# A change to a kernel

A Trainium2 kernel in raw Bass. Each change is traced through the code before it is run; then its result is given, and at the end why.

## The inputs

From the reference program:

~~~python
D_MODEL = 1024
BATCH = 1
SEQ = 1024
DEPTH = 2
DEC_BATCH = 1
DEC_SEQ = 32
PAST_LEN = 256
CHUNK = 64
HEAD_DIM = 64
SWA_HEADS = 8
SWA_KV_HEADS = 2
SWA_GROUP = SWA_HEADS // SWA_KV_HEADS
WINDOW = 128
WIN_CHUNKS = WINDOW // CHUNK
FOX_HEADS = 8
FOX_QBLK = 128
D_FF = 4 * D_MODEL
ROPE_THETA = 10000.0
EPS = 1e-6
SCALE = HEAD_DIM ** -0.5
W_QS = SWA_HEADS * HEAD_DIM
W_KS = SWA_KV_HEADS * HEAD_DIM
W_QF = FOX_HEADS * HEAD_DIM
SPLITS = tuple(np.cumsum([W_QS, W_KS, W_KS, W_QF, W_QF, W_QF]).tolist())
N_IN = SPLITS[-1] + FOX_HEADS
MIX_WIDTH = W_QS + W_QF
kernel_name = "hymba_swa_sink_fox_stream_step"
_drawn_inputs = setup_inputs
def setup_inputs(seed: int = 0) -> dict:
    key = jax.random.key(seed)
    ks = jax.random.split(key, 24)
    f32 = jnp.float32
    keep = min(WINDOW, PAST_LEN)
    nrm = lambda k, shape, s=1.0: (jax.random.normal(k, shape, f32) * s).astype(f32)
    return {
        "x_prompt": nrm(ks[0], (BATCH, SEQ, D_MODEL)),
        "x_sample": nrm(ks[1], (DEC_BATCH, DEC_SEQ, D_MODEL)),
        "c_prompt": nrm(ks[2], (BATCH, D_MODEL)),
        "c_sample": nrm(ks[3], (DEC_BATCH, D_MODEL)),
        "cache_swa_k": nrm(ks[4], (DEPTH, DEC_BATCH, keep, SWA_KV_HEADS, HEAD_DIM)),
        "cache_swa_v": nrm(ks[5], (DEPTH, DEC_BATCH, keep, SWA_KV_HEADS, HEAD_DIM)),
        "cache_fox_k": nrm(ks[6], (DEPTH, DEC_BATCH, PAST_LEN, FOX_HEADS, HEAD_DIM)),
        "cache_fox_v": nrm(ks[7], (DEPTH, DEC_BATCH, PAST_LEN, FOX_HEADS, HEAD_DIM)),
        "cache_fox_logf": jax.nn.log_sigmoid(nrm(ks[8], (DEPTH, DEC_BATCH, PAST_LEN, FOX_HEADS)) + 2.0),
        "w_in": nrm(ks[9], (DEPTH, D_MODEL, N_IN), D_MODEL ** -0.5),
        "b_forget": 2.0 + nrm(ks[10], (DEPTH, FOX_HEADS), 0.5),
        "sinks": nrm(ks[11], (DEPTH, SWA_HEADS), 0.5),
        "w_out": nrm(ks[12], (DEPTH, MIX_WIDTH, D_MODEL), MIX_WIDTH ** -0.5),
        "w_up": nrm(ks[13], (DEPTH, D_MODEL, D_FF), D_MODEL ** -0.5),
        "w_down": nrm(ks[14], (DEPTH, D_FF, D_MODEL), D_FF ** -0.5),
        "w_ada": nrm(ks[15], (DEPTH, D_MODEL, 6 * D_MODEL), D_MODEL ** -0.5),
        "b_ada": nrm(ks[16], (DEPTH, 6 * D_MODEL), 0.01),
        "g_pre_mix": 1.0 + nrm(ks[17], (DEPTH, D_MODEL), 0.05),
        "g_post_mix": 1.0 + nrm(ks[18], (DEPTH, D_MODEL), 0.05),
        "g_pre_mlp": 1.0 + nrm(ks[19], (DEPTH, D_MODEL), 0.05),
        "g_post_mlp": 1.0 + nrm(ks[20], (DEPTH, D_MODEL), 0.05),
    }
def setup_inputs(seed=0):
    import zlib
    import numpy as np
    out = dict(_drawn_inputs(seed))
    spreads = {}
    factors = {'sinks': 8.0, 'b_ada': 2.828}
    for name, (base, spread) in spreads.items():
        noise = np.random.default_rng([zlib.crc32(name.encode()), seed]).standard_normal(out[name].shape)
        drawn = base * np.exp(spread * noise) if base else spread * noise
        out[name] = __import__('jax').numpy.asarray(drawn.astype(out[name].dtype))
    for name, factor in factors.items():
        out[name] = (out[name] * factor).astype(out[name].dtype)
    return out
~~~

## The kernel

This version passes the check below. Parts that the changes do not touch are left out, as marked.

~~~python
from contextlib import ExitStack
import numpy as np
import concourse.bass as bass
from concourse import mybir
ALU = mybir.AluOpType
ACT = mybir.ActivationFunctionType
AX = mybir.AxisListType
F32 = mybir.dt.float32
F32R = mybir.dt.float32r
BF16 = mybir.dt.bfloat16
P = 128
D = 1024
KT = D // P
SEQ, NEW = 1024, 32
TOK = SEQ + NEW
NCH = 3
CH = TOK // NCH
TT = SEQ // P
# ... lines 19 to 21 left out
HD = 64
NH_S, NKV, NH_F = 8, 2, 8
PAST, WIN = 256, 128
N_IN = 2312
SCALE = HD ** -0.5
EPS = 1e-6
NEG = -1e30
C_QS, C_KS, C_QF, C_KF, C_VF = 0, 512, 768, 1280, 1792
D_FF = 4 * D
HG = 4
# ... lines 32 to 35 left out
N_TM, N_FM, N_WO, N_MLP = 5, 4, 4, 4
# ... lines 37 to 39 left out
TM_COLS = [(C_KS, 256), (C_QS, 256), (C_QS + 256, 256), (C_VF, 256), (C_VF + 256, 264)]
SLOTW = KT * 264
FOX_ORDER = [6, 7, 4, 5, 2, 3, 0, 1]
# ... lines 43 to 49 left out
def build(nc, a):
    ctx = ExitStack()
    with ctx:
# ... lines 53 to 57 left out
        FM = KT * TOK * 4
        hh = at("hh", [P, KT, TOK], F32R, 0)
        hl = at("hl", [P, KT, TOK], F32R, FM)
# ... lines 61 to 75 left out
        qf = at("qf", [P, 4, TOK], F32, o + 25728)
        kf = at("kf", [P, 4, TOK], F32, o + 42624)
        vf = at("vf", [P, TT + 1, 512], F32, o + 59520)
# ... lines 79 to 90 left out
        pbuf = [at(f"pbuf{i}", [P, SEQ], F32, sz + i * 4096) for i in range(2)]
# ... lines 92 to 98 left out
        fvh = at("fvh", [P, TT, 192], F32R, o)
        fvl = at("fvl", [P, TT, 192], F32R, o + 6144)
        q1 = [at("q1a", [P, SEQ], F32R, o + 12288), at("q1b", [P, SEQ], F32R, dz)]
        q2 = [at("q2a", [P, SEQ], F32R, o + 16384), at("q2b", [P, SEQ], F32R, dz + 4096)]
        k1 = [at("k1a", [P, SEQ], F32R, o + 20480), at("k1b", [P, SEQ], F32R, dz + 8192)]
        k2 = [at("k2a", [P, SEQ], F32R, dz + 12288), at("k2b", [P, SEQ], F32R, dz + 16384)]
        pth = [at(f"pth{i}", [P, 8 - 2 * i, 256], F32R, dz + 20480 + i * 16384) for i in range(2)]
        ptl = [at(f"ptl{i}", [P, 8 - 2 * i, 256], F32R, dz + 28672 + i * 14336) for i in range(2)]
# ... lines 107 to 127 left out
        ident = small("ident", [P, P], F32)
        onesd = small("onesd", [P, P], F32)
        tri = small("tri", [P, P], F32)
        cb = small("cb", [P, 512], BF16)
        identb = cb[:, 0:P]
        causb = cb[:, P:2 * P]
        winb = cb[:, 2 * P:4 * P]
        zerob = small("zerob", [P, P], BF16)
# ... lines 136 to 153 left out
        st = small("st", [P, 4, 20], F32)
# ... lines 155 to 160 left out
        ps = nc.alloc_psum_tensor("ps", [P, 8, 512], F32)
        xd = nc.dram_tensor("x_kept", [P, KT, TOK], F32, kind="Internal").ap()
        fd = nc.dram_tensor("f_rows", [NH_F, 2, SEQ], F32, kind="Internal").ap()
        S = {}
        def sm(name):
            if name not in S:
                S[name] = sem(name)
            return S[name]
# ... lines 169 to 205 left out
        NBT = [1 if FOX_ORDER[e % 8] < 4 else 2 for e in range(16)]
        BT = [sum(NBT[:e]) for e in range(17)]
        block = ctx.enter_context(nc.Block())
        @block.sync
        def _(sp):
# ... lines 211 to 224 left out
            with sp.Fori(0, DEPTH) as l:
# ... lines 226 to 250 left out
                for n in range(N_TM + N_FM):
                    c0, w = TM_COLS[n] if n < N_TM else ((C_QF, 256), (C_QF + 256, 256), (C_KF, 256), (C_KF + 256, 256))[n - N_TM]
# ... lines 253 to 261 left out
                sp.dma_start(a["p_fox_v"][l1, :, :].rearrange("l (i p) n -> p (l i) n", p=P), vf[:, 0:TT, :]).then_inc(sm("out_v"), 16)
                sp.dma_start(a["s_fox_v"][l1, :, :].rearrange("l p n -> (l p) n"), vf[NEWP:P, TT, :]).then_inc(sm("out_v"), 16)
# ... lines 264 to 278 left out
                        sp.dma_start(a["s_fox_k"][l1, :, :].rearrange("l p n -> (l p) n"), ko[i % 2][NEWP:P, :]).then_inc(sm(f"ko_out{i % 2}"), 16)
                sp.wait_ge(sm("f_lo"), 2 * (l + 1))
                sp.dma_start(fd, frow[:, :, :].bitcast(F32)).then_inc(sm("f_kept"), 16)
                for b in range(2, 16):
# ... lines 283 to 294 stand in the diff
                    sp.dma_start(t[:, :, :], c_[l1, :, :].rearrange("l (c p) n -> p (l c) n", p=P)).then_inc(sm("cache_in"), 16)
                for d in range(2):
                    sp.dma_start(cks[:, :, d, :], a["cache_swa_k"][l1, :, :].rearrange("l p (g e) -> (l p) g e", g=NKV)).then_inc(sm("cache_in"), 16)
                sp.dma_start(cvs[:, :], a["cache_swa_v"][l1, :, :].rearrange("l p n -> (l p) n")).then_inc(sm("cache_in"), 16)
                wait_apart(sp, ("const_in", 64), ("fo_lo", (l + 1) * 8))
# ... lines 300 to 307 left out
                def load_mlp(m, b):
                    if b < 2:
                        src = a["w_up"][l1, :, bass.ds((m * 2 + b) * 256, 256)].rearrange("l (k p) n -> p (l k) n", p=P)
                    else:
                        src = a["w_down"][l1, bass.ds(m * HG * P, HG * P), (b - 2) * 512:(b - 1) * 512].rearrange("l (k p) n -> p (l k) n", p=P)
                    load_w(l, W_MLP0 + b, src, l * NW + W_MLP0 + m * 4 + b)
# ... lines 314 to 366 left out
        def _(act):
            def copy(out, in_, **kw):
                return act.activation(out, in_, ACT.Copy, **kw)
# ... lines 370 to 415 left out
            with act.Fori(0, DEPTH) as l:
# ... lines 417 to 429 left out
                for q, it in enumerate(PJ):
                    if it[0] == "t":
# ... lines 432 to 443 left out
                        if u < 3:
# ... lines 445 to 447 left out
                            src = ps[:, 4 + nr % 2, 0:n_ * P].rearrange("p (t n) -> p t n", t=n_)[:, :, w0:w1]
# ... lines 449 to 484 left out
                def k_hi(g):
                    r = slice(64 * g, 64 * g + 64)
                    copy(sk1[g][0:64, :], ks[r, 0:SEQ]).then_inc(sm("sk_hi"), 1)
                    copy(sk1[g][64:128, :], ks[r, 0:SEQ]).then_inc(sm("sk_hi"), 1)
                def v_hi(g):
# ... lines 490 to 492 left out
                    src = vs[:, 0:TT, None, 64 * g:64 * g + 64].broadcast_to([P, TT, 2, 64])
                    copy(dst, src).then_inc(sm("sv_hi"), 1)
                def q_hi(w):
                    g, i = w // 8, w % 8
                    if w >= 2:
                        act.wait_ge(sm("s_mm"), l * 16 + w - 1)
                    for d in range(2):
                        r = slice(64 * d, 64 * d + 64)
                        copy(sq1[w % 2][r, d:4:2, :], qs[r, 2 * g:2 * g + 2, i * P:(i + 1) * P], scale=SCALE).then_inc(sm("sq_hi"), 1)
                def expo(w):
                    W = P if w % 8 == 0 else 256
                    s4 = st[:, w % 4, :]
                    act.wait_ge(sm("s_mn"), l * 16 + w + 1)
                    if w >= 2:
                        act.wait_ge(sm("st_mm"), l * 16 + w - 1)
                    else:
                        act.wait_ge(sm("f_kept"), (l + 1) * 16)
                    for x in range(4):
                        ins = act.activation(pbuf[w % 2][:, x * W:(x + 1) * W],
                                             ps[:, 2 * (w % 2) + x // 2, (x % 2) * 256:(x % 2) * 256 + W], ACT.Exp,
                                             bias=s4[:, 4 + x:5 + x], accum_out=s4[:, 8 + x:9 + x])
                    ins.then_inc(sm("s_exp"), 1)
                    act.wait_ge(sm("s_smx"), l * 16 + w + 1)
                    act.activation(s4[:, 12:16], s4[:, 12:16], ACT.Exp).then_inc(sm("s_es"), 1)
                def pt_hi(w):
                    nk = 1 if w % 8 == 0 else 2
                    act.wait_ge(sm("st_mm"), l * 16 + w + 1)
                    if w >= 2:
                        act.wait_ge(sm("so_mm"), l * 16 + w - 1)
                    copy(spth[w % 2][:, 0:nk, :, :],
                         ps[:, 4:4 + nk, :].rearrange("p k (h n) -> p k h n", h=4)).then_inc(sm("st_hi"), 1)
                def o_hi(w):
                    g, i = w // 8, w % 8
                    act.wait_ge(sm("so_mm"), l * 16 + w + 1)
                    copy(hh[:, 2 * g:2 * g + 2, i * P:(i + 1) * P],
# ... lines 528 to 542 stand in the diff
                        k_hi(1)
                    if w == 8:
# ... lines 545 to 601 stand in the diff
                    copy(kft[:, :, c * P:(c + 1) * P], ps[:, c, :].rearrange("p (t n) -> p t n", t=4))
                copy(kft[:, :, PAST:], kf[:, :, SEQ:TOK])
                copy(kst[:, :, 0:WIN], ps[:, 2, 0:256].rearrange("p (g n) -> p g n", g=2))
                for g in range(2):
                    for d in range(2):
                        copy(kst[64 * d:64 * d + 64, g, WIN:], ks_new[64 * g:64 * g + 64, :])
                copy(fs[:, :], ps[0:NH_F, 3, 0:PAST + NEW])
                copy(fsn[:, :], ps[0:NH_F, 3, 0:PAST + NEW], scale=-1.0).then_inc(sm("ck_ev"), 1)
                copy(aqs[:, 0:4, :], qs_new[:, :, :], scale=SCALE).then_inc(sm("aq_ok"), 1)
                copy(aqs[:, 4:8, :], qf[:, :, SEQ:TOK], scale=SCALE).then_inc(sm("aq_ok"), 1)
                for w in range(4):
                    W = WIN + NEW if w < 2 else PAST + NEW
                    s4 = st[:, w, :]
# ... lines 615 to 617 left out
                    act.activation(ap[:, 0:W], ps[:, w % 2, 0:W], ACT.Exp, bias=s4[:, 1:2], accum_out=s4[:, 2:3]).then_inc(sm("a_exp"), 1)
                    if w < 2:
                        act.wait_ge(sm("a_smx"), l * 2 + w + 1)
                        act.activation(s4[:, 3:4], s4[:, 3:4], ACT.Exp).then_inc(sm("a_es"), 1)
# ... lines 622 to 626 left out
                    if w % 2:
                        act.wait_ge(sm("ao_mm"), l * 4 + w + 1)
                        t0 = 0 if w < 2 else 4
                        copy(hh[:, t0:t0 + 4, SEQ:TOK], ps[:, 3, 0:P].rearrange("p (t n) -> p t n", t=4)).then_inc(sm("ao_hi"), 1)
                    if w < 2:
                        split_hi(l, W_WO0 + w)
                for r in range(2):
                    for q in range(12):
# ... lines 635 to 638 left out
                        copy(y[:, r * 4 + b * 2 + j, c * CH:(c + 1) * CH], ps[:, q % 4, 0:CH]).then_inc(sm("y_ev"), 1)
# ... lines 640 to 701 left out
        def _(dve):
# ... lines 703 to 754 left out
            with dve.Fori(0, DEPTH) as l:
# ... lines 756 to 780 left out
                for q, it in enumerate(PJ):
# ... lines 782 to 788 left out
                    if u < 3:
                        nh = 2 if u == 0 else 4
                        src = ps[:, b, 0:nh * HD].rearrange("p (h s f) -> p h s f", h=nh, s=2)
                        t1 = rt1[:, 0:nh * HD].rearrange("p (h s f) -> p h s f", h=nh, s=2)
# ... lines 793 to 839 left out
                def v_lo(g):
                    dve.wait_ge(sm("sv_hi"), l * 2 + g + 1)
                    half = lambda t: t[:, :, :].rearrange("p t (a n) -> p t a n", n=64)[:, :, 0:3:2, :]
                    dve.tensor_tensor(half(svl), vs[:, 0:TT, None, 64 * g:64 * g + 64].broadcast_to([P, TT, 2, 64]),
                                      half(svh).bitcast(F32), ALU.subtract).then_inc(sm("sv_lo"), 1)
                def q_lo(w):
                    g, i = w // 8, w % 8
                    for d in range(2):
                        r, ro_ = slice(64 * d, 64 * d + 64), slice(64 - 64 * d, 128 - 64 * d)
                        dve.wait_ge(sm("sq_hi"), l * 32 + 2 * w + d + 1)
                        ins = dve.scalar_tensor_tensor(out=sq1[w % 2][ro_, d:4:2, :], in0=qs[r, 2 * g:2 * g + 2, i * P:(i + 1) * P], scalar=SCALE,
                                                       in1=sq1[w % 2][r, d:4:2, :].bitcast(F32), op0=ALU.mult, op1=ALU.subtract)
                    ins.then_inc(sm("sq_lo"), 1)
                def row_max(w):
                    g = w // 8
                    W = P if w % 8 == 0 else 256
                    s4 = st[:, w % 4, :]
                    b = 2 * (w % 2)
                    dve.wait_ge(sm("s_mm"), l * 16 + w + 1)
                    dve.tensor_reduce(s4[:, 0:4], ps[:, b:b + 2, :].rearrange("p b (h n) -> p (b h) n", h=2)[:, :, 0:W], AX.X, ALU.max,
                                      negate=True).then_inc(sm("s_nm"), 1)
                    dve.wait_ge(sm("s_nm"), l * 16 + w + 1)
                    dve.tensor_tensor(s4[:, 4:8], s4[:, 0:4], nsnk[:, 4 * g:4 * g + 4], ALU.min).then_inc(sm("s_mn"), 1)
                    dve.wait_ge(sm("s_mn"), l * 16 + w + 1)
                    dve.tensor_tensor(s4[:, 12:16], s4[:, 4:8], snk[:, 4 * g:4 * g + 4], ALU.add).then_inc(sm("s_smx"), 1)
                def normalize(w):
                    W = P if w % 8 == 0 else 256
                    s4 = st[:, w % 4, :]
                    dve.wait_ge(sm("s_exp"), l * 16 + w + 1)
                    dve.wait_ge(sm("s_es"), l * 16 + w + 1)
                    dve.tensor_tensor(s4[:, 16:20], s4[:, 8:12], s4[:, 12:16], ALU.add).then_inc(sm("s_den"), 1)
                    dve.wait_ge(sm("s_den"), l * 16 + w + 1)
                    dve.reciprocal(s4[:, 16:20], s4[:, 16:20]).then_inc(sm("s_rd"), 1)
                    dve.wait_ge(sm("s_rd"), l * 16 + w + 1)
                    pv = pbuf[w % 2][:, 0:4 * W].rearrange("p (h n) -> p h n", h=4)
                    dve.tensor_tensor(pv, pv, s4[:, 16:20][:, :, None].broadcast_to([P, 4, W]), ALU.mult).then_inc(sm("s_norm"), 1)
                def pt_lo(w):
                    nk = 1 if w % 8 == 0 else 2
                    dve.wait_ge(sm("st_hi"), l * 16 + w + 1)
                    dve.tensor_tensor(sptl[w % 2][:, 0:nk, :, :].rearrange("p k h n -> p k (h n)"), ps[:, 4:4 + nk, :],
                                      spth[w % 2][:, 0:nk, :, :].rearrange("p k h n -> p k (h n)").bitcast(F32), ALU.subtract).then_inc(sm("st_lo"), 1)
                def o_lo(w):
                    g, i = w // 8, w % 8
                    dve.wait_ge(sm("so_hi"), l * 16 + w + 1)
                    j = 2 * (N_ADA1 + w)
                    dve.tensor_tensor(mod[:, j:j + 2, :], ps[:, 6 + w % 2, 256:260].rearrange("p (j s) -> p j s", s=2),
                                      vt[:, j:j + 2][:, :, None].broadcast_to([P, 2, 2]), ALU.add).then_inc(sm("ada_ev"), 1)
                    dve.tensor_tensor(hl[:, 2 * g:2 * g + 2, i * P:(i + 1) * P], ps[:, 6 + w % 2, 0:256].rearrange("p (t n) -> p t n", t=2),
# ... lines 888 to 904 stand in the diff
                        k_lo(1)
                    if w == 8:
# ... lines 907 to 969 stand in the diff
                    dve.wait_ge(sm("a_mm"), l * 4 + w + 1)
                    if w < 2:
                        dve.tensor_reduce(s4[:, 0:1], ps[:, w % 2, 0:W], AX.X, ALU.max, negate=True).then_inc(sm("a_nm"), 1)
                        dve.wait_ge(sm("a_nm"), l * 2 + w + 1)
                        dve.tensor_tensor(s4[:, 1:2], s4[:, 0:1], ssnk[:, 1, w:w + 1], ALU.min).then_inc(sm("a_mn"), 1)
                        dve.wait_ge(sm("a_mn"), l * 4 + w + 1)
                        dve.tensor_tensor(s4[:, 3:4], s4[:, 1:2], ssnk[:, 0, w:w + 1], ALU.add).then_inc(sm("a_smx"), 1)
                        dve.wait_ge(sm("a_es"), l * 2 + w + 1)
                        dve.wait_ge(sm("a_exp"), l * 4 + w + 1)
                        dve.tensor_tensor(s4[:, 4:5], s4[:, 2:3], s4[:, 3:4], ALU.add).then_inc(sm("a_den"), 1)
                        dve.wait_ge(sm("a_den"), l * 2 + w + 1)
                        dve.reciprocal(s4[:, 5:6], s4[:, 4:5]).then_inc(sm("a_rd"), 1)
                    else:
                        dve.tensor_reduce(s4[:, 1:2], ps[:, w % 2, 0:W], AX.X, ALU.max, negate=True).then_inc(sm("a_mn"), 1)
                        dve.wait_ge(sm("a_exp"), l * 4 + w + 1)
                        dve.reciprocal(s4[:, 5:6], s4[:, 2:3]).then_inc(sm("a_rd"), 1)
                    dve.wait_ge(sm("a_rd"), l * 4 + w + 1)
                    dve.tensor_scalar(ap[:, 0:W], ap[:, 0:W], s4[:, 5:6], None, ALU.mult).then_inc(sm("a_norm"), 1)
                    if w in (1, 2):
                        split_lo(l, W_WO0 + w - 1)
                    if w % 2:
                        t0 = 0 if w < 2 else 4
                        dve.wait_ge(sm("ao_hi"), 2 * l + w // 2 + 1)
                        dve.tensor_tensor(hl[:, t0:t0 + 4, SEQ:TOK], ps[:, 3, 0:P].rearrange("p (t n) -> p t n", t=4),
                                          hh[:, t0:t0 + 4, SEQ:TOK].bitcast(F32), ALU.subtract).then_inc(sm("ao_lo"), 1)
# ... lines 995 to 1045 left out
        def _(pe):
# ... lines 1047 to 1079 left out
            with pe.Fori(0, DEPTH) as l:
# ... lines 1081 to 1100 left out
                for q, it in enumerate(PJ):
# ... lines 1102 to 1113 left out
                    if it[0] == "t":
# ... lines 1115 to 1124 left out
                        last = i == TT
                    else:
# ... lines 1127 to 1133 left out
                        last = j == 1 and c == NCH - 1
# ... lines 1135 to 1156 left out
                def scores(w):
                    g, i = w // 8, w % 8
                    W = P if i == 0 else 256
                    k0 = 0 if i == 0 else (i - 1) * P
# ... lines 1161 to 1164 left out
                    for bb in range(2):
                        bank = 2 * (w % 2) + bb
# ... lines 1167 to 1176 left out
                def p_transposes(w):
                    W = P if w % 8 == 0 else 256
                    pe.wait_ge(sm("s_norm"), l * 16 + w + 1)
                    pe.wait_ge(sm("st_lo"), l * 16 + w)
                    for kb in range(W // P):
                        for hd in range(4):
                            ins = pe.transpose(ps[:, 4 + kb, hd * P:(hd + 1) * P], pbuf[w % 2][:, hd * W + kb * P:hd * W + (kb + 1) * P], ident[:, :])
                    ins.then_inc(sm("st_mm"), 1)
                def products(w):
# ... lines 1186 to 1193 left out
                    todo = [(kb, d) for kb in range(len(kbs)) for d in range(2)]
                    for x, (kb, d) in enumerate(todo):
                        vsl = slice(64 * d, 64 * d + P)
                        out = ps[:, 6 + w % 2, 0:256]
                        ins = three(out, svh[:, kbs[kb], vsl], svl[:, kbs[kb], vsl],
                                    spth[w % 2][:, kb, 2 * d:2 * d + 2, :], sptl[w % 2][:, kb, 2 * d:2 * d + 2, :], x, len(todo))
                    ins.then_inc(sm("so_mm"), 1)
                pe.wait_ge(sm("sz_ok"), 2 * (l + 1))
# ... lines 1202 to 1267 stand in the diff
                pe.wait_ge(sm("fo_lo"), (l + 1) * 8)
                for c in range(2):
                    for t in range(4):
                        pe.transpose(ps[:, c, t * P:(t + 1) * P], ckf[:, c, t * P:(t + 1) * P], ident[:, :])
                for g in range(2):
                    pe.transpose(ps[:, 2, g * P:(g + 1) * P], cks[:, g, :, :].rearrange("p d e -> p (d e)"), ident[:, :])
                pe.matmul(ps[0:NH_F, 3, 0:P], lc[:, 0, :], tri[:, :], start=True, stop=False, skip_group_check=True)
                pe.matmul(ps[0:NH_F, 3, P:2 * P], lc[:, 1, :], tri[:, :], start=False, stop=False, skip_group_check=True)
                pe.matmul(ps[0:NH_F, 3, P:2 * P], lcs[:, 0, :], onesd[:, :], start=False, stop=False, skip_group_check=True)
                pe.matmul(ps[0:NH_F, 3, 2 * P:2 * P + NEW], logf[NEWP:P, TT, :], tri[NEWP:P, NEWP:P], start=False, stop=False, skip_group_check=True)
                pe.matmul(ps[0:NH_F, 3, 2 * P:2 * P + NEW], lcs[:, 1, :], onesd[:, 0:NEW], start=False, stop=True,
                          skip_group_check=True).then_inc(sm("ck_tr"), 1)
                for w in range(4):
# ... lines 1281 to 1286 left out
                    for hd in range(4):
                        h = 4 * (w % 2) + hd
                        r = slice(64 * (h % 2), 64 * (h % 2) + 64)
# ... lines 1290 to 1393 left out
def constants():
# ... lines 1395 to 1399 left out
    half = HD // 2
# ... lines 1401 to 1415 left out
    ins = {
        "x_prompt": A(x_prompt).reshape(SEQ, D), "x_sample": A(x_sample).reshape(NEW, D),
        "c_rows": np.concatenate([A(c_prompt).reshape(KT, P), A(c_sample).reshape(KT, P)]),
        "cache_swa_k": A(cache_swa_k).reshape(DEPTH, WIN, P), "cache_swa_v": A(cache_swa_v).reshape(DEPTH, WIN, P),
        "cache_fox_k": A(cache_fox_k).reshape(DEPTH, PAST, 512), "cache_fox_v": A(cache_fox_v).reshape(DEPTH, PAST, 512),
        "cache_fox_logf": A(cache_fox_logf).reshape(DEPTH, PAST, NH_F),
# ... lines 1422 to 1446 left out
~~~

## The check

Each version is built for the chip and then run in the instruction-level simulator with its race detector on. The run must end, and the outputs must be finite and agree with the reference within bounds. A version can fail by a data race, a semaphore race, a deadlock, NaN or inf, wrong values, a read of memory that it has not written, or a refusal by the build. The simulator fills memory that was never written with NaN and refuses most reads of bytes that still belong to an earlier tile.

## Change 1, to the kernel above

~~~diff
--- before.py
+++ after.py
@@ -283,12 +283,16 @@
                     wait_apart(sp, ("cb_ok", 1), ("ada_mm", l * N_ADA + N_ADA1 + b - 1))
                     load_ada(b)
                 wait_apart(sp, ("const_in", 64), ("f_kept", (l + 1) * 16), ("fz_ok", 5 * (l + 1)))
-                with sp.Fori(0, 4) as t:
+                def load_rows(t, h):
+                    row = fd[bass.ds(t * 2 + h, 1), :, :].rearrange("h s n -> (h s) n")
+                    sp.dma_start(k2[h][64:66, :].bitcast(F32), row).then_inc(sm(f"frow_in{h}"), 16)
+                    sp.dma_start(q2[h][66:68, :].bitcast(F32), row).then_inc(sm(f"frow_in{h}"), 16)
+                load_rows(0, 0)
+                load_rows(0, 1)
+                with sp.Fori(1, 4) as t:
                     for h in range(2):
-                        sp.wait_ge(sm("fs_mm"), (l * 4 + t) * 16)
-                        row = fd[bass.ds(t * 2 + h, 1), :, :].rearrange("h s n -> (h s) n")
-                        sp.dma_start(k2[h][64:66, :].bitcast(F32), row).then_inc(sm(f"frow_in{h}"), 16)
-                        sp.dma_start(q2[h][66:68, :].bitcast(F32), row).then_inc(sm(f"frow_in{h}"), 16)
+                        sp.wait_ge(sm("fs_mm"), (l * 4 + t) * 16 - 8 + 8 * h)
+                        load_rows(t, h)
                 sp.wait_ge(sm("pv_mm"), (l + 1) * 4 * 8)
                 cs = (a["cache_fox_k"], a["cache_fox_v"])
                 for t, c_ in zip((ckf, cvf), cs):
@@ -528,15 +532,17 @@
                          ps[:, 6 + w % 2, 0:256].rearrange("p (t n) -> p t n", t=2)).then_inc(sm("so_hi"), 1)
                 act.wait_ge(sm("w_used"), l * NW + W_WO0)
                 k_hi(0)
-                for w in range(-2, 17):
-                    if 0 <= w + 2 < 16:
-                        q_hi(w + 2)
+                q_hi(0)
+                q_hi(1)
+                for w in range(-1, 18):
                     if 0 <= w + 1 < 16:
                         expo(w + 1)
                     if 0 <= w < 16:
                         pt_hi(w)
-                    if 0 <= w - 1 < 16:
-                        o_hi(w - 1)
+                    if 0 <= w - 2 < 16:
+                        o_hi(w - 2)
+                    if 2 <= w + 3 < 16:
+                        q_hi(w + 3)
                     if w == -1:
                         v_hi(0)
                     if w == 0:
@@ -545,57 +551,76 @@
                         v_hi(1)
                 act.wait_ge(sm("so_lo"), (l + 1) * 16)
                 act.wait_ge(sm("fz_ok"), 5 * (l + 1))
-                with act.Fori(0, 4) as t:
+                def stack_hi(t, h, part):
+                    pr = l * 4 + t
+                    r = slice(64 * h, 64 * h + 64)
+                    t1 = bass.ds(t, 1)
+                    act.wait_ge(sm("fs_mm"), pr * 16 if h or fox_first else pr * 16 - 8)
+                    if part == 0:
+                        src = qf[r, t1, 0:SEQ].rearrange("p t n -> p (t n)")
+                        copy(q1[h][r, :], src, scale=SCALE).then_inc(sm("fq_hi"), 1)
+                        copy(q2[h][0:64, :], src, scale=SCALE).then_inc(sm("fq_hi"), 1)
+                    else:
+                        src = kf[r, t1, 0:SEQ].rearrange("p t n -> p (t n)")
+                        copy(k1[h][0:64, :], src).then_inc(sm("fq_hi"), 1)
+                        copy(k1[h][64:128, :], src).then_inc(sm("fq_hi"), 1)
+                def expo(t, e):
+                    pr = l * 4 + t
+                    i = FOX_ORDER[e % 8]
+                    n, nb = (i + 1) * P, (1 if i < 4 else 2)
+                    s4 = st[:, e % 4, :]
+                    act.wait_ge(sm("fs_nm"), pr * 16 + e + 1)
+                    before = BT[e - 1] if e >= 1 else 0 if fox_first else BT[15] - 24
+                    act.wait_ge(sm("ft_mm"), pr * 24 + before)
+                    act.activation(pbuf[e % 2][:, 0:n].rearrange("p (c n) -> p c n", c=nb),
+                                   ps[:, 2 * (e % 2):2 * (e % 2) + nb, 0:n // nb], ACT.Exp,
+                                   bias=s4[:, 0:1], accum_out=s4[:, 1:2]).then_inc(sm("fs_exp"), 1)
+                def o_hi(t, b):
+                    act.wait_ge(sm("pv_mm"), (l * 4 + t) * 8 + (6, 8)[b])
+                    c0 = (512, 0)[b]
+                    copy(hh[:, bass.ds(t + 4, 1), c0:c0 + 512].rearrange("p t n -> p (t n)"),
+                         ps[:, 6 + b, :]).then_inc(sm("fo_hi"), 1)
+                def fox_pair(t, first, last):
                     pr = act.snap(l * 4 + t)
-                    def stacks_hi(h):
-                        r = slice(64 * h, 64 * h + 64)
-                        t1 = bass.ds(t, 1)
-                        qsrc = qf[r, t1, 0:SEQ].rearrange("p t n -> p (t n)")
-                        ksrc = kf[r, t1, 0:SEQ].rearrange("p t n -> p (t n)")
-                        act.wait_ge(sm("fs_mm"), pr * 16)
-                        copy(q1[h][r, :], qsrc, scale=SCALE).then_inc(sm("fq_hi"), 1)
-                        copy(q2[h][0:64, :], qsrc, scale=SCALE).then_inc(sm("fq_hi"), 1)
-                        copy(k1[h][0:64, :], ksrc).then_inc(sm("fq_hi"), 1)
-                        copy(k1[h][64:128, :], ksrc).then_inc(sm("fq_hi"), 1)
-                    def expo(e):
-                        i = FOX_ORDER[e % 8]
-                        n, nb = (i + 1) * P, (1 if i < 4 else 2)
-                        s4 = st[:, e % 4, :]
-                        act.wait_ge(sm("fs_nm"), pr * 16 + e + 1)
-                        act.wait_ge(sm("ft_mm"), pr * 24 + BT[max(0, e - 1)])
-                        act.activation(pbuf[e % 2][:, 0:n].rearrange("p (c n) -> p c n", c=nb),
-                                       ps[:, 2 * (e % 2):2 * (e % 2) + nb, 0:n // nb], ACT.Exp,
-                                       bias=s4[:, 0:1], accum_out=s4[:, 1:2]).then_inc(sm("fs_exp"), 1)
                     def pt_hi(e):
                         i = FOX_ORDER[e % 8]
                         jb = (e // 2) % 2
-                        act.wait_ge(sm("pv_mm"), pr * 8 + max(0, e // 2 - 1))
+                        act.wait_ge(sm("pv_mm"), pr * 8 + (max(0, e // 2 - 1) if first else e // 2 - 1))
                         for bb in range(NBT[e]):
                             g = BT[e] + bb
                             k0, k1_ = 4 * bb, min(4 * bb + 4, i + 1)
                             act.wait_ge(sm("ft_mm"), pr * 24 + g + 1)
                             copy(pth[jb][:, k0:k1_, (i % 2) * P:(i % 2 + 1) * P],
                                  ps[:, 4 + g % 2, 0:(k1_ - k0) * P].rearrange("p (k n) -> p k n", n=P)).then_inc(sm("ft_hi"), 1)
-                    def o_hi(b):
-                        act.wait_ge(sm("pv_mm"), pr * 8 + (6, 8)[b])
-                        c0 = (512, 0)[b]
-                        copy(hh[:, bass.ds(t + 4, 1), c0:c0 + 512].rearrange("p t n -> p (t n)"),
-                             ps[:, 6 + b, :]).then_inc(sm("fo_hi"), 1)
-                    stacks_hi(0)
-                    act.wait_ge(sm("pv_mm"), pr * 8)
-                    vdst = fvh[:, :, :].rearrange("p t (a n) -> p t a n", n=64)[:, :, 0:3:2, :]
-                    vsrc = vf[:, 0:TT, bass.ds(t * P, P)].rearrange("p t (a n) -> p t a n", n=64)
-                    copy(vdst, vsrc).then_inc(sm("fv_hi"), 1)
-                    for e in range(-1, 16):
-                        if e + 1 < 16:
-                            expo(e + 1)
+                    for e in range(16):
+                        if e < 15:
+                            expo(t, e + 1)
+                        elif not last:
+                            expo(t + 1, 0)
+                        pt_hi(e)
+                        if e < 2:
+                            stack_hi(t, 1, e)
                         if e == 1:
-                            stacks_hi(1)
-                        if e >= 0:
-                            pt_hi(e)
+                            act.wait_ge(sm("pv_mm"), pr * 8)
+                            vdst = fvh[:, :, :].rearrange("p t (a n) -> p t a n", n=64)[:, :, 0:3:2, :]
+                            vsrc = vf[:, 0:TT, bass.ds(t * P, P)].rearrange("p t (a n) -> p t a n", n=64)
+                            copy(vdst, vsrc).then_inc(sm("fv_hi"), 1)
+                            if not first:
+                                o_hi(t - 1, 1)
+                        if e in (8, 9) and not last:
+                            stack_hi(t + 1, 0, e - 8)
                         if e == 13:
-                            o_hi(0)
-                    o_hi(1)
+                            o_hi(t, 0)
+                fox_first = True
+                stack_hi(0, 0, 0)
+                stack_hi(0, 0, 1)
+                expo(0, 0)
+                fox_pair(0, True, False)
+                fox_first = False
+                with act.Fori(1, 3) as t:
+                    fox_pair(t, False, False)
+                fox_pair(3, False, True)
+                o_hi(3, 1)
                 act.wait_ge(sm("ck_tr"), l + 1)
                 act.wait_ge(sm("new_kept"), 3 * (l + 1))
                 for c in range(2):
@@ -888,17 +913,19 @@
                                       hh[:, 2 * g:2 * g + 2, i * P:(i + 1) * P].bitcast(F32), ALU.subtract).then_inc(sm("so_lo"), 1)
                 dve.wait_ge(sm("nsnk_ok"), l + 1)
                 k_lo(0)
-                for w in range(-2, 17):
-                    if 0 <= w + 2 < 16:
-                        q_lo(w + 2)
+                q_lo(0)
+                q_lo(1)
+                for w in range(-1, 18):
                     if 0 <= w + 1 < 16:
                         row_max(w + 1)
-                    if 0 <= w < 16:
-                        pt_lo(w)
                     if 0 <= w - 1 < 16:
-                        o_lo(w - 1)
+                        pt_lo(w - 1)
                     if 0 <= w + 1 < 16:
                         normalize(w + 1)
+                    if 0 <= w - 2 < 16:
+                        o_lo(w - 2)
+                    if 2 <= w + 3 < 16:
+                        q_lo(w + 3)
                     if w == -1:
                         v_lo(0)
                     if w == 0:
@@ -907,63 +934,87 @@
                         v_lo(1)
                 dve.wait_ge(sm("ada_ev"), (l + 1) * 17)
                 coefs([1, 2, 3])
-                with dve.Fori(0, 4) as t:
-                    pr = dve.snap(l * 4 + t)
-                    def stacks_lo(h):
-                        r, ro_ = slice(64 * h, 64 * h + 64), slice(64 - 64 * h, 128 - 64 * h)
-                        t1 = bass.ds(t, 1)
-                        dve.wait_ge(sm("fq_hi"), pr * 8 + 4 * h + 4)
+                def stack_lo(t, h, part):
+                    pr = l * 4 + t
+                    r, ro_ = slice(64 * h, 64 * h + 64), slice(64 - 64 * h, 128 - 64 * h)
+                    t1 = bass.ds(t, 1)
+                    dve.wait_ge(sm("fq_hi"), pr * 8 + 4 * h + 2 * part + 2)
+                    if part == 0:
                         dve.scalar_tensor_tensor(out=q1[h][ro_, :], in0=qf[r, t1, 0:SEQ].rearrange("p t n -> p (t n)"), scalar=SCALE,
                                                  in1=q1[h][r, :].bitcast(F32), op0=ALU.mult, op1=ALU.subtract).then_inc(sm("fq_lo"), 1)
+                    else:
                         dve.tensor_tensor(k2[h][0:64, :], kf[r, t1, 0:SEQ].rearrange("p t n -> p (t n)"), k1[h][r, :].bitcast(F32),
                                           ALU.subtract).then_inc(sm("fq_lo"), 1)
-                    def row_max(e):
-                        i = FOX_ORDER[e % 8]
-                        n, nb = (i + 1) * P, (1 if i < 4 else 2)
-                        b = 2 * (e % 2)
-                        dve.wait_ge(sm("fs_mm"), pr * 16 + e + 1)
-                        dve.tensor_reduce(st[:, e % 4, 0:1], ps[:, b:b + nb, 0:n // nb], AX.XY, ALU.max, negate=True).then_inc(sm("fs_nm"), 1)
-                    def normalize(e):
-                        i = FOX_ORDER[e % 8]
-                        n = (i + 1) * P
-                        s4 = st[:, e % 4, :]
-                        dve.wait_ge(sm("fs_exp"), pr * 16 + e + 1)
-                        dve.reciprocal(s4[:, 2:3], s4[:, 1:2]).then_inc(sm("fs_rd"), 1)
-                        dve.wait_ge(sm("fs_rd"), pr * 16 + e + 1)
-                        dve.tensor_scalar(pbuf[e % 2][:, 0:n], pbuf[e % 2][:, 0:n], s4[:, 2:3], None, ALU.mult).then_inc(sm("fs_norm"), 1)
-                    def pt_lo(e):
-                        i = FOX_ORDER[e % 8]
-                        jb = (e // 2) % 2
-                        for bb in range(NBT[e]):
-                            g = BT[e] + bb
-                            k0, k1_ = 4 * bb, min(4 * bb + 4, i + 1)
-                            dve.wait_ge(sm("ft_hi"), pr * 24 + g + 1)
-                            dve.tensor_tensor(ptl[jb][:, k0:k1_, (i % 2) * P:(i % 2 + 1) * P],
-                                              ps[:, 4 + g % 2, 0:(k1_ - k0) * P].rearrange("p (k n) -> p k n", n=P),
-                                              pth[jb][:, k0:k1_, (i % 2) * P:(i % 2 + 1) * P].bitcast(F32), ALU.subtract).then_inc(sm("ft_lo"), 1)
-                    def o_lo(b):
-                        dve.wait_ge(sm("fo_hi"), pr * 2 + b + 1)
-                        c0 = (512, 0)[b]
-                        t4 = bass.ds(t + 4, 1)
-                        dve.tensor_tensor(hl[:, t4, c0:c0 + 512].rearrange("p t n -> p (t n)"), ps[:, 6 + b, :],
-                                          hh[:, t4, c0:c0 + 512].rearrange("p t n -> p (t n)").bitcast(F32), ALU.subtract).then_inc(sm("fo_lo"), 1)
-                    stacks_lo(0)
-                    dve.wait_ge(sm("fv_hi"), pr + 1)
-                    half = lambda t_: t_[:, :, :].rearrange("p t (a n) -> p t a n", n=64)[:, :, 0:3:2, :]
-                    dve.tensor_tensor(half(fvl), vf[:, 0:TT, bass.ds(t * P, P)].rearrange("p t (a n) -> p t a n", n=64),
-                                      half(fvh).bitcast(F32), ALU.subtract).then_inc(sm("fv_lo"), 1)
-                    for e in range(-1, 16):
-                        if e + 1 < 16:
-                            row_max(e + 1)
+                def row_max(t, e):
+                    pr = l * 4 + t
+                    i = FOX_ORDER[e % 8]
+                    n, nb = (i + 1) * P, (1 if i < 4 else 2)
+                    b = 2 * (e % 2)
+                    dve.wait_ge(sm("fs_mm"), pr * 16 + e + 1)
+                    dve.tensor_reduce(st[:, e % 4, 0:1], ps[:, b:b + nb, 0:n // nb], AX.XY, ALU.max, negate=True).then_inc(sm("fs_nm"), 1)
+                def normalize(t, e):
+                    pr = l * 4 + t
+                    i = FOX_ORDER[e % 8]
+                    n = (i + 1) * P
+                    s4 = st[:, e % 4, :]
+                    dve.wait_ge(sm("fs_exp"), pr * 16 + e + 1)
+                    dve.reciprocal(s4[:, 2:3], s4[:, 1:2]).then_inc(sm("fs_rd"), 1)
+                    dve.wait_ge(sm("fs_rd"), pr * 16 + e + 1)
+                    dve.tensor_scalar(pbuf[e % 2][:, 0:n], pbuf[e % 2][:, 0:n], s4[:, 2:3], None, ALU.mult).then_inc(sm("fs_norm"), 1)
+                def pt_lo(t, e):
+                    pr = l * 4 + t
+                    i = FOX_ORDER[e % 8]
+                    jb = (e // 2) % 2
+                    for bb in range(NBT[e]):
+                        g = BT[e] + bb
+                        k0, k1_ = 4 * bb, min(4 * bb + 4, i + 1)
+                        dve.wait_ge(sm("ft_hi"), pr * 24 + g + 1)
+                        dve.tensor_tensor(ptl[jb][:, k0:k1_, (i % 2) * P:(i % 2 + 1) * P],
+                                          ps[:, 4 + g % 2, 0:(k1_ - k0) * P].rearrange("p (k n) -> p k n", n=P),
+                                          pth[jb][:, k0:k1_, (i % 2) * P:(i % 2 + 1) * P].bitcast(F32), ALU.subtract).then_inc(sm("ft_lo"), 1)
+                def o_lo(t, b):
+                    dve.wait_ge(sm("fo_hi"), (l * 4 + t) * 2 + b + 1)
+                    c0 = (512, 0)[b]
+                    t4 = bass.ds(t + 4, 1)
+                    dve.tensor_tensor(hl[:, t4, c0:c0 + 512].rearrange("p t n -> p (t n)"), ps[:, 6 + b, :],
+                                      hh[:, t4, c0:c0 + 512].rearrange("p t n -> p (t n)").bitcast(F32), ALU.subtract).then_inc(sm("fo_lo"), 1)
+                def fox_pair(t, first, last):
+                    for e in range(16):
+                        if e < 15:
+                            row_max(t, e + 1)
+                        elif not last:
+                            row_max(t + 1, 0)
+                        if e >= 1:
+                            pt_lo(t, e - 1)
+                        elif not first:
+                            pt_lo(t - 1, 15)
+                        if e < 15:
+                            normalize(t, e + 1)
+                        elif not last:
+                            normalize(t + 1, 0)
+                        if e < 2:
+                            stack_lo(t, 1, e)
                         if e == 1:
-                            stacks_lo(1)
-                        if e >= 0:
-                            pt_lo(e)
-                        if e + 1 < 16:
-                            normalize(e + 1)
+                            dve.wait_ge(sm("fv_hi"), l * 4 + t + 1)
+                            half = lambda t_: t_[:, :, :].rearrange("p t (a n) -> p t a n", n=64)[:, :, 0:3:2, :]
+                            dve.tensor_tensor(half(fvl), vf[:, 0:TT, bass.ds(t * P, P)].rearrange("p t (a n) -> p t a n", n=64),
+                                              half(fvh).bitcast(F32), ALU.subtract).then_inc(sm("fv_lo"), 1)
+                            if not first:
+                                o_lo(t - 1, 1)
+                        if e in (9, 10) and not last:
+                            stack_lo(t + 1, 0, e - 9)
                         if e == 13:
-                            o_lo(0)
-                    o_lo(1)
+                            o_lo(t, 0)
+                stack_lo(0, 0, 0)
+                stack_lo(0, 0, 1)
+                row_max(0, 0)
+                normalize(0, 0)
+                fox_pair(0, True, False)
+                with dve.Fori(1, 3) as t:
+                    fox_pair(t, False, False)
+                fox_pair(3, False, True)
+                pt_lo(3, 15)
+                o_lo(3, 1)
                 for w in range(4):
                     W = WIN + NEW if w < 2 else PAST + NEW
                     s4 = st[:, w, :]
@@ -1202,66 +1253,76 @@
                 pe.wait_ge(sm("f_lo"), 2 * (l + 1))
                 pe.wait_ge(sm("ko_ev"), (l + 1) * (TT + 1))
                 pe.wait_ge(sm("rtr_ev"), (l + 1) * NR)
-                for w in range(-1, 17):
-                    if 0 <= w + 1 < 16:
-                        scores(w + 1)
+                for w in range(-2, 17):
+                    if 0 <= w + 2 < 16:
+                        scores(w + 2)
                     if 0 <= w < 16:
                         p_transposes(w)
                     if 0 <= w - 1 < 16:
                         products(w - 1)
                 wait_apart(pe, ("zero_ok", 1), ("so_lo", (l + 1) * 16), ("fz_ok", 5 * (l + 1)))
-                with pe.Fori(0, 4) as t:
-                    pr = pe.snap(l * 4 + t)
-                    def scores(e):
-                        h, i = e // 8, FOX_ORDER[e % 8]
-                        n, nb = (i + 1) * P, (1 if i < 4 else 2)
-                        w = n // nb
-                        if e % 8 == 0:
-                            pe.wait_ge(sm("fq_lo"), pr * 4 + 2 * h + 2)
-                            pe.wait_ge(sm(f"frow_in{h}"), (pr + 1) * 32)
-                        pe.wait_ge(sm("fs_exp"), pr * 16 + max(0, e - 1))
-                        qb = slice(i * P, (i + 1) * P)
-                        for c in range(nb):
-                            out = ps[:, 2 * (e % 2) + c, 0:w]
-                            pe.matmul(out, q1[h][:, qb], k1[h][:, c * w:(c + 1) * w], start=True, stop=False)
-                            ins = pe.matmul(out, q2[h][0:68, qb], k2[h][0:68, c * w:(c + 1) * w], start=False, stop=(c < nb - 1))
-                        ins = pe.matmul(ps[:, 2 * (e % 2) + nb - 1, w - P:w], identb, causb, start=False, stop=True)
-                        ins.then_inc(sm("fs_mm"), 1)
-                    def p_transposes(e):
-                        i = FOX_ORDER[e % 8]
-                        pe.wait_ge(sm("fs_norm"), pr * 16 + e + 1)
-                        for bb in range(NBT[e]):
-                            g = BT[e] + bb
-                            pe.wait_ge(sm("ft_lo"), pr * 24 + max(0, g - 1))
-                            k0, k1_ = 4 * bb, min(4 * bb + 4, i + 1)
-                            for kb in range(k0, k1_):
-                                ins = pe.transpose(ps[:, 4 + g % 2, (kb - k0) * P:(kb - k0 + 1) * P], pbuf[e % 2][:, kb * P:(kb + 1) * P], ident[:, :])
-                            ins.then_inc(sm("ft_mm"), 1)
-                    def products(jj):
-                        h, J, jb = jj // 4, 3 - jj % 4, jj % 2
-                        bank, half = (6, J - 2) if J >= 2 else (7, J)
-                        if h == 0 and J in (3, 1):
-                            pe.wait_ge(sm("fo_lo"), pr * 2)
-                            pe.matmul(ps[:, bank, :], zerob[:, :], cb[:, :], start=True, stop=False, skip_group_check=True)
-                        pe.wait_ge(sm("ft_lo"), pr * 24 + BT[2 * jj + 2])
-                        if jj == 0:
-                            pe.wait_ge(sm("fv_lo"), pr + 1)
-                        vsl = slice(64 * h, 64 * h + P)
-                        for kb in range(2 * J + 2):
-                            q0 = P if kb == 2 * J + 1 else 0
-                            out = ps[:, bank, half * 256 + q0:half * 256 + 256]
-                            mh, ml = pth[jb][:, kb, q0:256], ptl[jb][:, kb, q0:256]
-                            for wv, mv in ((fvh, mh), (fvh, ml), (fvl, mh)):
-                                ins = pe.matmul(out, wv[:, kb, vsl], mv, start=False, stop=(kb == 2 * J + 1 and wv is fvl), skip_group_check=True)
-                        ins.then_inc(sm("pv_mm"), 1)
-                    for e in range(-1, 16):
-                        if e + 1 < 16:
-                            scores(e + 1)
-                        if e >= 0:
-                            p_transposes(e)
-                        if e >= 2 and e % 2 == 0:
-                            products(e // 2 - 1)
-                    products(7)
+                def scores(t, e, first=False):
+                    pr = l * 4 + t
+                    h, i = e // 8, FOX_ORDER[e % 8]
+                    n, nb = (i + 1) * P, (1 if i < 4 else 2)
+                    w = n // nb
+                    if e % 8 == 0:
+                        pe.wait_ge(sm("fq_lo"), pr * 4 + 2 * h + 2)
+                        pe.wait_ge(sm(f"frow_in{h}"), (pr + 1) * 32)
+                    pe.wait_ge(sm("fs_exp"), pr * 16 + (max(0, e - 1) if first else e - 1))
+                    qb = slice(i * P, (i + 1) * P)
+                    for c in range(nb):
+                        out = ps[:, 2 * (e % 2) + c, 0:w]
+                        pe.matmul(out, q1[h][:, qb], k1[h][:, c * w:(c + 1) * w], start=True, stop=False)
+                        pe.matmul(out, q2[h][0:68, qb], k2[h][0:68, c * w:(c + 1) * w], start=False, stop=(c < nb - 1))
+                    pe.matmul(ps[:, 2 * (e % 2) + nb - 1, w - P:w], identb, causb, start=False, stop=True).then_inc(sm("fs_mm"), 1)
+                def p_transposes(t, e, first):
+                    pr = l * 4 + t
+                    i = FOX_ORDER[e % 8]
+                    pe.wait_ge(sm("fs_norm"), pr * 16 + e + 1)
+                    for bb in range(NBT[e]):
+                        g = BT[e] + bb
+                        pe.wait_ge(sm("ft_lo"), pr * 24 + (max(0, g - 1) if first else g - 1))
+                        k0, k1_ = 4 * bb, min(4 * bb + 4, i + 1)
+                        for kb in range(k0, k1_):
+                            ins = pe.transpose(ps[:, 4 + g % 2, (kb - k0) * P:(kb - k0 + 1) * P], pbuf[e % 2][:, kb * P:(kb + 1) * P], ident[:, :])
+                        ins.then_inc(sm("ft_mm"), 1)
+                def products(t, jj):
+                    pr = l * 4 + t
+                    h, J, jb = jj // 4, 3 - jj % 4, jj % 2
+                    bank, half = (6, J - 2) if J >= 2 else (7, J)
+                    if h == 0 and J in (3, 1):
+                        pe.wait_ge(sm("fo_lo"), pr * 2)
+                        pe.matmul(ps[:, bank, :], zerob[:, :], cb[:, :], start=True, stop=False, skip_group_check=True)
+                    pe.wait_ge(sm("ft_lo"), pr * 24 + BT[2 * jj + 2])
+                    if jj == 0:
+                        pe.wait_ge(sm("fv_lo"), pr + 1)
+                    vsl = slice(64 * h, 64 * h + P)
+                    for kb in range(2 * J + 2):
+                        q0 = P if kb == 2 * J + 1 else 0
+                        out = ps[:, bank, half * 256 + q0:half * 256 + 256]
+                        mh, ml = pth[jb][:, kb, q0:256], ptl[jb][:, kb, q0:256]
+                        for wv, mv in ((fvh, mh), (fvh, ml), (fvl, mh)):
+                            ins = pe.matmul(out, wv[:, kb, vsl], mv, start=False, stop=(kb == 2 * J + 1 and wv is fvl), skip_group_check=True)
+                    ins.then_inc(sm("pv_mm"), 1)
+                def fox_pair(t, first, last):
+                    for e in range(16):
+                        if e < 14:
+                            scores(t, e + 2)
+                        elif not last:
+                            scores(t + 1, e - 14)
+                        p_transposes(t, e, first)
+                        if e % 2 == 0 and e >= 2:
+                            products(t, e // 2 - 1)
+                        elif e == 0 and not first:
+                            products(t - 1, 7)
+                scores(0, 0, True)
+                scores(0, 1, True)
+                fox_pair(0, True, False)
+                with pe.Fori(1, 3) as t:
+                    fox_pair(t, False, False)
+                fox_pair(3, False, True)
+                products(3, 7)
                 pe.wait_ge(sm("cache_in"), (l + 1) * 80)
                 pe.wait_ge(sm("lcs_ok"), 2 * (l + 1))
                 pe.wait_ge(sm("ft_lo"), (l + 1) * 96)
~~~

### Trace

**Step 1. Hunks in diff order.**
- SP: pair 0's `k2`/`q2` row loads lose their `fs_mm` wait. Later pairs wait for `(l*4+t)*16 - 8 + 8*h`.
- ACT sliding-window loop: `q_hi(w+3)` moves to the end of the trip and `o_hi` becomes `w-2`. This touches `sq1`, `spth` and banks 4 to 7.
- ACT fox: `Fori(0, 4)` becomes pair 0, `Fori(1, 3)` and pair 3. Work on the next pair's stacks moves into trips 8 and 9, `expo(t+1, 0)` into trip 15. A Python flag `fox_first` selects wait values on `fs_mm` and `ft_mm`.
- DVE window loop: `pt_lo(w-1)`, `o_lo(w-2)`, `q_lo(w+3)`.
- DVE fox: the same split into pairs, with `stack_lo(t+1, 0, e-9)` at trips 9 and 10.
- PE: scores run two ahead in both loops, and `products(t-1, 7)` moves into the next pair's trip 0.

**Step 2. SP rows.** Can a load overwrite `k2[0]` while it is read? Scores with e 0 to 7 have h = 0, so only they read `k2[0]` and `q2[0]`. For t = 1, l = 0, h = 0 the wait is 16 - 8 = 8, which is all eight of them; for h = 1 it is 16. For pair 0 of l = 1 the `fs_mm` wait is gone, but `f_kept` of 32 and `fz_ok` of 10 come first. What orders `fz_ok` itself is in left-out lines.

**Step 3. Window loop, progress.** PE trip w issues `scores(w+2)`, `p_transposes(w)`, `products(w-1)`.
- First trips: `scores(0)` needs `q_lo(0)`, which ACT and DVE now do before their loops. ACT's `q_hi(2)` at w = -1 waits for `s_mm` of 1, which is `scores(0)` at PE trip -2.
- Middle, w = 5: `scores(7)` needs `q_lo(7)`, done at DVE trip 4. `p_transposes(5)` needs `s_norm` of 6 (DVE trip 4) and `st_lo` of 5, which is `pt_lo(4)`, early in DVE trip 5 after `row_max(6)`. `scores(6)` was at PE trip 4, so there is no cycle. `products(4)` needs `pt_lo(4)`, whose `pt_hi(4)` is at ACT trip 4.
- Last: `o_hi(15)` and `o_lo(15)` fall at w = 17, and `range(-1, 18)` includes it.

**Step 4. Window loop, reuse.** Can `scores(w+2)` overwrite banks still being read by `expo(w)`? The waits in `scores` are left out. DVE issues `q_lo(w+2)` after `normalize(w)`, which waits for `s_exp` of w+1, so a wait on `sq_lo` would carry the order. `expo(w)` waits for `st_mm` of w-1, so `pbuf[w%2]` is free. `pt_hi(w)` waits for `so_mm` of w-1, freeing `spth[w%2]`. `v_hi(1)` at w = 8 rewrites `svh`. The preceding `o_hi(6)` now reaches `so_mm` of 7 rather than 8, so `products(7)` must be covered inside the left-out lines of `v_hi`. The printed code decides neither way.

**Step 5. Fox, ACT before and at the start of pair 0 (l = 0).** The flag is set by `fox_first = True`, then come `stack_hi(0, 0, 0)`, `stack_hi(0, 0, 1)` and `expo(0, 0)`. With pr = 0 the first two wait for `fs_mm` of 0. `expo(0, 0)` waits for `fs_nm` of 1 and `ft_mm` of 0. DVE's `stack_lo(0, 0, 0)` needs `fq_hi` of 2 and part 1 needs 4; ACT supplies both. PE's `scores(0, 0, True)` needs `fq_lo` of 2. Pair 0 starts.

Trip 0 runs `expo(0, 1)`, `pt_hi(0)`, `stack_hi(0, 1, 0)`; trip 1 runs `expo(0, 2)`, `pt_hi(1)`, `stack_hi(0, 1, 1)`, and the copy into `fvh`. All waits with pr = 0 are met by PE's `scores(e+2)` and `p_transposes(e)`. PE's `scores(0, 8)` is at PE trip 6 and needs `fq_lo` of 4, given by DVE trips 0 and 1.

**Step 6. Fox, ACT trip 8 of pair 0.** What does the early stack call wait for? The call is `if e in (8, 9) and not last: stack_hi(t + 1, 0, e - 8)`, so with t = 0 it is `stack_hi(1, 0, 0)`. Inside, `pr = l * 4 + t` gives 1, and the wait is `act.wait_ge(sm("fs_mm"), pr * 16 if h or fox_first else pr * 16 - 8)`.

Here h = 0. `fox_first = False` is executed only after `fox_pair(0, True, False)` returns, and the helper reads the variable when called, so it is True. The wait is therefore `fs_mm` of 16, not 8: every score of pair 0.

How far can PE go? ACT has issued `expo(0, 0)` up to `expo(0, 9)`, since trip 8 issues `expo(0, 9)` first. So `fs_exp` can reach 10 at most. PE's `scores(0, e)` waits for `fs_exp` of e-1: e = 11 needs 10 and passes, e = 12 needs 11 and does not. So `fs_mm` can reach 12 at most.

`expo(0, 10)` is at ACT trip 9, behind the wait for 16 on the same engine. ACT waits for scores 12 to 15; `scores(0, 12)` waits for `expo(0, 10)`.

**Step 7. Could another increment release it?** The printed `fs_mm` increment is the last matmul of the fox `scores`, once per e. At l = 0 there is no earlier layer to leave a surplus. At l = 1 the base is 64 and the target 80, with the same shortfall. `scores(1, 0)` would also count, but PE issues it at trip 14, after `scores(0, 12)` at trip 10. The Trainium skill's pages on PSUM and the tensor engine say ScalarE's queue is strict FIFO and matmuls start and complete in program order, so neither engine passes its blocked instruction. The cycle closes on every schedule.

**Step 8. Remaining places, briefly.**
- Middle pairs: with the flag False, `stack_hi(t+1, 0, 0)` waits for pr*16 - 8, which is eight scores of pair t, and PE can have issued twelve. That form is live.
- `expo(t+1, 0)` in pair 0 takes `before = 0`, asking for `ft_mm` of 24. `p_transposes(0, 15)` needs `expo(0, 15)`, already issued at trip 14, and `ft_lo` of 22, which is `pt_lo` up to e = 13. That would be satisfiable. In later pairs `BT[15] - 24` is 23 - 24 = -1, which frees `pbuf[0]` after e = 14.
- `products(t-1, 7)` at PE trip 0 precedes the `fvh` rewrite, guarded by `act.wait_ge(sm("pv_mm"), pr * 8)`.
- `o_hi(t-1, 1)` and `o_lo(t-1, 1)` at trip 1 finish before PE's `products(t, 0)` at trip 2, which waits for `fo_lo` of `pr * 2`.

**Step 9. Weighing.** One fault is certain. In pair 0 of the first layer, ACT stops at trip 8 on `fs_mm` of 16 while PE stops at `scores(0, 12)` on `fs_exp` of 11. DVE, SP and the later waits stall behind them. The printed operands look legal to build, and no ordering fault appeared in the printed lines before that point; only left-out waits of the window loop could hide an earlier race. The forecast is that the simulator will stop with engines waiting on each other.

Verdict before the run: it deadlocks (chance of passing: 3 in 100).

### Result

The version deadlocked.

~~~text
DeadlockException: Deadlock detected!
simulate(): machine quiescent with 16 timeline(s) still parked — deadlock:
  Core 0: PE waits for ACT, ACT waits for PE.
  The program has branches, so an instruction said to be still to come may never run.
  Core 0: PE is stuck at I-9613 (Matmult, kernel.py:1276): fs_exp (Sem191) is 10 and must be >= 11. ACT I-1913 (Activation, kernel.py:575) adds 1 on each pass of its loop, and ACT is stuck in that loop at I-2041; 47 more instructions would add to it.
  Core 0: ACT is stu
~~~

## Trying a fix

Step 6 found this: PE's `fs_exp` at 10, needing 11, is `scores(0, 12)`, while ACT waits in `stack_hi(1, 0, 0)`; its text is cut. A per-call argument must replace `fox_first`, which `expo(1, 0)` misread too, as Step 8 noted.

~~~diff
--- before.py
+++ after.py
@@ -552,9 +552,9 @@
                 act.wait_ge(sm("so_lo"), (l + 1) * 16)
                 act.wait_ge(sm("fz_ok"), 5 * (l + 1))
-                def stack_hi(t, h, part):
+                def stack_hi(t, h, part, first=False):
                     pr = l * 4 + t
                     r = slice(64 * h, 64 * h + 64)
                     t1 = bass.ds(t, 1)
-                    act.wait_ge(sm("fs_mm"), pr * 16 if h or fox_first else pr * 16 - 8)
+                    act.wait_ge(sm("fs_mm"), pr * 16 if h or first else pr * 16 - 8)
                     if part == 0:
                         src = qf[r, t1, 0:SEQ].rearrange("p t n -> p (t n)")
@@ -565,5 +565,5 @@
                         copy(k1[h][0:64, :], src).then_inc(sm("fq_hi"), 1)
                         copy(k1[h][64:128, :], src).then_inc(sm("fq_hi"), 1)
-                def expo(t, e):
+                def expo(t, e, first=False):
                     pr = l * 4 + t
                     i = FOX_ORDER[e % 8]
@@ -571,5 +571,5 @@
                     s4 = st[:, e % 4, :]
                     act.wait_ge(sm("fs_nm"), pr * 16 + e + 1)
-                    before = BT[e - 1] if e >= 1 else 0 if fox_first else BT[15] - 24
+                    before = BT[e - 1] if e >= 1 else 0 if first else BT[15] - 24
                     act.wait_ge(sm("ft_mm"), pr * 24 + before)
                     act.activation(pbuf[e % 2][:, 0:n].rearrange("p (c n) -> p c n", c=nb),
@@ -612,10 +612,8 @@
                         if e == 13:
                             o_hi(t, 0)
-                fox_first = True
-                stack_hi(0, 0, 0)
-                stack_hi(0, 0, 1)
-                expo(0, 0)
+                stack_hi(0, 0, 0, True)
+                stack_hi(0, 0, 1, True)
+                expo(0, 0, True)
                 fox_pair(0, True, False)
-                fox_first = False
                 with act.Fori(1, 3) as t:
                     fox_pair(t, False, False)
~~~

`stack_hi(1, 0, 0)` now waits for `fs_mm` of 8, the last reader of the h = 0 stacks, and PE can issue twelve scores by then. `expo(1, 0)` waits for `ft_mm` of 23, after the last read of `pbuf[0]`. The opening calls keep non-negative counts. The later pair boundaries trace as live and ordered. The remaining risk is a race in the reordered window loop, whose left-out waits are unseen, though it ran to the fox phase. Chance of passing: 88 in 100.

The patched version passed the check.

The run confirms that the deadlock is gone and that the printed counts suffice under the checker; the patched version was not run on a chip. The patch cures the fault: the early stack copies and the two-ahead scores all stay. It gives up nothing, and the printed code shows no other place to mend. The `expo` half was never run alone, so the pass does not prove it was needed.

## Why change 1 failed

The rule: a wait placed ahead of work on an in-order engine may ask only for a count that the other engine can reach without that work. It comes from the code's wait counts and from the Trainium skill's page on PSUM, by which ScalarE is strict FIFO and matmuls run in program order.

Before the change, `stacks_hi(0)` ran at the head of each pair, after every `expo` of the pair before had been issued. A wait for all sixteen scores was then reachable. A chip would hang too (not run).

The trace in hindsight. Step 6 decided it, with Step 7 ruling out another increment. Recounting supports one number that they left out: `p_transposes(0, 9)` needs `ft_lo` of at most 14, which `pt_lo` of e = 8 supplies, so PE does reach `scores(0, 12)`.

Step 8's claim that `ft_mm` of 24 would be satisfiable holds by recount; it was not a second fault.

Steps 2 and 4 left `fz_ok` ordering, the waits in window `scores`, and `v_hi(1)` against `products(7)` to left-out lines. The failing run, which stopped in the first layer, does not settle them for the second; the patched version's pass, with those lines unchanged, does so for the checker only.

To carry over. When work is moved ahead of other work on an in-order engine, evaluate each of its waits at the new call, with any flag that it reads as it stands there, and compare the count with what the other engine can reach while this engine is blocked.
